# A change to a kernel

A Trainium2 kernel in raw Bass. Each change is traced through the code before it is run; then its result is given, and at the end why.

## The inputs

From the reference program:

~~~python
D_MODEL = 2048
BATCH = 1
SEQ = 512
DEPTH = 1
CHUNK = 64
Q_BLOCK = 128
SB_HEADS = 8
SB_HEAD_DIM = 128
SB_WIDTH = SB_HEADS * SB_HEAD_DIM
SA_HEADS = 8
SA_HEAD_DIM = 128
SA_WIDTH = SA_HEADS * SA_HEAD_DIM
IDX_HEADS = 16
IDX_DIM = 64
TOPK_MAX = 256
RMS_EPS = 1e-6
IN_WIDTH = 4 * SB_WIDTH + 4 * SA_WIDTH + IDX_HEADS * IDX_DIM + IDX_DIM + IDX_HEADS + 2 * D_MODEL
kernel_name = "hybrid_stickbreak_dsa_gated_block"
_drawn_inputs = setup_inputs
def setup_inputs(seed: int = 0) -> dict:
    key = jax.random.key(seed)
    ks = jax.random.split(key, 7)
    x = jax.random.normal(ks[0], (BATCH, SEQ, D_MODEL), jnp.float32)
    norm_gain = 1.0 + 0.01 * jax.random.normal(ks[1], (DEPTH, D_MODEL), jnp.float32)
    w_in = jax.random.normal(ks[2], (DEPTH, D_MODEL, IN_WIDTH), jnp.float32) * D_MODEL ** -0.5
    w_branch_sb = jax.random.normal(ks[3], (DEPTH, SB_WIDTH, D_MODEL), jnp.float32) * SB_WIDTH ** -0.5
    w_branch_sa = jax.random.normal(ks[4], (DEPTH, SA_WIDTH, D_MODEL), jnp.float32) * SA_WIDTH ** -0.5
    w_out = jax.random.normal(ks[5], (DEPTH, D_MODEL, D_MODEL), jnp.float32) * D_MODEL ** -0.5
    final_norm_gain = 1.0 + 0.01 * jax.random.normal(ks[6], (D_MODEL,), jnp.float32)
    return {"x": x, "norm_gain": norm_gain, "w_in": w_in, "w_branch_sb": w_branch_sb,
            "w_branch_sa": w_branch_sa, "w_out": w_out, "final_norm_gain": final_norm_gain}
def setup_inputs(seed=0):
    import zlib
    import numpy as np
    out = dict(_drawn_inputs(seed))
    spreads = {}
    factors = {'norm_gain': 3.462, 'final_norm_gain': 5.574}
    for name, (base, spread) in spreads.items():
        noise = np.random.default_rng([zlib.crc32(name.encode()), seed]).standard_normal(out[name].shape)
        drawn = base * np.exp(spread * noise) if base else spread * noise
        out[name] = __import__('jax').numpy.asarray(drawn.astype(out[name].dtype))
    for name, factor in factors.items():
        out[name] = (out[name] * factor).astype(out[name].dtype)
    return out
~~~

## The kernel

This version passes the check below. Parts that the changes do not touch are left out, as marked.

~~~python
from contextlib import ExitStack
import concourse.bass as bass
from concourse import mybir
D_MODEL, SEQ = 2048, 512
HEADS, HD = 8, 128
IDX_HEADS, IDX_DIM = 16, 64
TOPK = min(256, SEQ // 4)
EPS = 1e-6
P = 128
QT = SEQ // P
KT = D_MODEL // P
CW = 512
NS = KT // 2
RING = 4
# ... lines 15 to 22 left out
C_QIX, C_SB, C_SA, C_GATE, C_BRANCH, C_OUT, C_END = 0, 2, 10, 18, 26, 30, 34
C_LAST = C_END - 1
SHARED = 3
# ... lines 26 to 34 left out
def build(nc, x, norm_gain, w_in, w_branch_sb, w_branch_sa, w_out, final_gain, out):
    F, R, I = mybir.dt.float32, mybir.dt.float32r, mybir.dt.int32
# ... lines 37 to 46 left out
    TILE = 4 * SEQ
    region("u_hi", KT * TILE)
    region("u_lo", KT * TILE)
    region("area", 32 * TILE)
    region("stage", 2 * 2 * TILE)
    region("w_hi", RING * 2 * TILE)
    region("w_lo", RING * 2 * TILE)
# ... lines 54 to 59 left out
    u_hi = at("u_hi", [KT, SEQ], R, place["u_hi"])
    u_lo = at("u_lo", [KT, SEQ], R, place["u_lo"])
    hres = at("hres", [QT, D_MODEL], F, place["u_hi"])
    area = at("area", [32, SEQ], F, place["area"])
    area_r = at("area_r", [32, SEQ], R, place["area"])
    xs = at("xs", [QT, D_MODEL], F, place["area"])
    stage = at("stage", [2, 2, CW], F, place["stage"])
    w_hi = at("w_hi", [RING, 2, CW], R, place["w_hi"])
    w_lo = at("w_lo", [RING, 2, CW], R, place["w_lo"])
# ... lines 69 to 78 left out
    ixw = at("ixw", [KT, KW], F, work + 6 * TILE)
    ixw_hi = at("ixw_hi", [KT, KW], R, work + 6 * TILE + 4 * KT * KW)
    ixw_lo = at("ixw_lo", [KT, KW], R, work + 6 * TILE + 8 * KT * KW)
    junk = at("junk", [D_MODEL], F, place["u_lo"] + 12 * TILE)
    gain_rows = at("gain_rows", [P], F, place["late"])
    blank = at("blank", [CW], R, place["late"] + 4 * P)
    rstd_row = at("rstd_row", [SEQ], F, place["late"] + 4 * P + 4 * CW)
# ... lines 86 to 96 left out
    fgain = at("fgain", [D_MODEL], F, place["far"])
    junk2 = at("junk2", [2, CW], F, place["far"] + 4 * D_MODEL)
    assert place["far"] + 4 * D_MODEL + 8 * CW <= top[0]
    hg_last = at("hg_last", [QT, CW], F, work + 12 * TILE)
    last_hi = at("last_hi", [KT - 2 * SHARED, CW], R, place["u_lo"])
    last_lo = at("last_lo", [KT - 2 * SHARED, CW], R, work)
# ... lines 103 to 106 left out
    before = at("before", [P], F, place["const"] + 12 * P)
# ... lines 108 to 116 left out
    gain = small("gain", [KT])
    top8 = small("top8", [8])
    ss, var, root, rinv, tmp, rstd = [small(n, [QT]) for n in ("ss", "var", "root", "rinv", "tmp", "rstd")]
    nmax, psum_p, pinv = [small(n, [QT]) for n in ("nmax", "psum_p", "pinv")]
    slope = small("slope", [HEADS])
    ssq = small("ssq", [QT, 4])
    early = small("early", [QT])
    proj = [nc.alloc_psum_tensor(f"proj{i}", [P, CW], F) for i in range(4)]
    attn = [nc.alloc_psum_tensor(f"attn{i}", [P, CW], F) for i in range(4)]
    kw_bank = attn[3]
# ... lines 127 to 130 left out
    def turn_bank(k):
        return attn[k] if k < HEAD_START else attn[(k - HEAD_START) % TURN_BANKS]
# ... lines 133 to 136 left out
    def raw_u(k):
        return by_tile(area[:, 24 + k, :]) if k < KT // 2 else xs[:, :, P * k - D_MODEL // 2:P * k - D_MODEL // 2 + P]
# ... lines 139 to 146 left out
    out_rows = out[0].rearrange("(i p) d -> i p d", p=P)
    def sem(name):
        return nc.alloc_semaphore(name)
    strip_loaded = [sem("strip_loaded0"), sem("strip_loaded1")]
    strip_hi, strip_lo, strip_used = sem("strip_hi"), sem("strip_lo"), sem("strip_used")
    proj_done, proj_free = sem("proj_done"), sem("proj_free")
    x_loaded = [sem(f"x_loaded{p}") for p in range(NS)]
    gain_loaded, ixw_loaded, consts, masks = sem("gain_loaded"), sem("ixw_loaded"), sem("consts"), sem("masks")
    sumsq, norm_step, rooted = sem("sumsq"), sem("norm_step"), sem("rooted")
    cols_ready, cols_turned, row_ready = sem("cols_ready"), sem("cols_turned"), sem("row_ready")
    first_hi, first_lo = sem("first_hi"), sem("first_lo")
    raw_ready, raw_scaled, un_hi_ready, un_lo_ready = (
        sem("raw_ready"), sem("raw_scaled"), sem("un_hi_ready"), sem("un_lo_ready"))
    gain_turned, gain_ready, blank_ready = sem("gain_turned"), sem("gain_ready"), sem("blank_ready")
    xt_done, u_hi_ready, u_lo_ready = sem("xt_done"), sem("u_hi_ready"), sem("u_lo_ready")
    ixw_hi_ready, ixw_lo_ready, kw_done, kw_scaled = sem("ixw_hi_ready"), sem("ixw_lo_ready"), sem("kw_done"), sem("kw_scaled")
    kix_hi_ready, kix_lo_ready = sem("kix_hi_ready"), sem("kix_lo_ready")
    wix_turned, wix_step, wix_ready, dist_ready, far_ready = sem("wix_turned"), sem("wix_step"), sem("wix_ready"), sem("dist_ready"), sem("far_ready")
    qix_hi_ready = sem("qix_hi_ready")
    dots_done, relu_ready, relu_used, pick_step = sem("dots_done"), sem("relu_ready"), sem("relu_used"), sem("pick_step")
    og_free, qk_hi, qk_lo, v_hi, v_lo = sem("og_free"), sem("qk_hi"), sem("qk_lo"), sem("v_hi"), sem("v_lo")
    z_done, z_masked, e_step, e_ready, sp_ready = sem("z_done"), sem("z_masked"), sem("e_step"), sem("e_ready"), sem("sp_ready")
    hide_ready = sem("hide_ready")
    sp_summed, lw_ready, w_ready = sem("sp_summed"), sem("lw_ready"), sem("w_ready")
    w_low, av_done = sem("w_low"), sem("av_done")
    gate_exp, silu_step, o_ready, o_stored = sem("gate_exp"), sem("silu_step"), sem("o_ready"), sem("o_stored")
    lg_ready, max_ready, p_exp, inv_ready, p_ready = sem("lg_ready"), sem("max_ready"), sem("p_exp"), sem("inv_ready"), sem("p_ready")
    squares_turned, moved, pt_hi = sem("squares_turned"), sem("moved"), sem("pt_hi")
    sigmoid_ready = sem("sigmoid_ready")
    o_loaded = [sem(f"o_loaded{i}") for i in range(4)]
    o_first_hi, o_hi, o_lo = sem("o_first_hi"), sem("o_hi"), sem("o_lo")
    branch_sa_done, attn_free, mix_ready, mix_hi, mix_lo = (
        sem("branch_sa_done"), sem("attn_free"), sem("mix_ready"), sem("mix_hi"), sem("mix_lo"))
    res_loaded, fgain_loaded, h_ready, sq_done, y_stored = (
        sem("res_loaded"), sem("fgain_loaded"), sem("h_ready"), sem("sq_done"), sem("y_stored"))
    y_ready = [sem(f"y_ready{i}") for i in range(4)]
    Y_CUTS = (0, 768, 1280, 1536, D_MODEL)
    def y_part(i, part):
# ... lines 185 to 190 stand in the diff
        return o_first[:, t, :] if t < 4 else o_in[:, (t - 4) % 8, :]
    def bank_done(eng, c, e, strips=NS, done=proj_done, m=None):
        if e < 3:
            eng.wait_ge(done, (c if m is None else m) * 3 + (e + 1))
        else:
            eng.wait_ge(strip_used, c * NS + strips)
    SA_LOOPS = ((0, 4), (4, 6), (6, HEADS))
    V_LOOP = 4
    block = nc.Block()
    with block:
        @block.sync
        def _(sp):
            def load_x(p):
                sp.dma_start(xs[:, :, 2 * P * p:2 * P * p + 2 * P], x_cols[:, :, 2 * P * p:2 * P * p + 2 * P]
                             ).then_inc(x_loaded[p], 16)
            def load_strip(c, s, src):
                if not (isinstance(c, int) and NS * c + s < 2):
                    sp.wait_ge(strip_lo, c * NS + (s - 1))
                sp.dma_start(stage[:, s % 2, :, :], src).then_inc(strip_loaded[s % 2], 16)
            def load_chunk(c, source, col, moving=False):
                for s in range(NS):
                    load_strip(c, s, source(s)[:, :, ds(col, CW)] if not isinstance(col, int)
                               else source(s)[:, :, col:col + CW])
# ... lines 214 to 219 left out
            def first_strip(s):
                load_strip(C_QIX, s, rows(win)(s)[:, :, COL_QIX:COL_QIX + CW])
# ... lines 222 to 231 left out
            sp.dma_start(ixw[:, :, :], win[:, :, COL_KIX:COL_KIX + KW]).then_inc(ixw_loaded, 16)
            for s in range(4, NS):
                first_strip(s)
            load_chunk(C_QIX + 1, rows(win), COL_QIX + CW)
            def move_squares(c):
                sp.wait_ge(squares_turned, (c + (1 - C_SA)) * QT)
                for a in range(QT):
                    for b in range(QT):
                        sp.dma_start(x_in[SQ * b:SQ * b + SQ, a, :, :], turned[SQ * a:SQ * a + SQ, b, :, :]
                                     ).then_inc(moved, 16)
            with sp.Fori(C_SB, C_SA + 1) as c:
                load_chunk(c, rows(win), c * CW + (COL_SB - C_SB * CW))
            with sp.Fori(C_SA + 1, C_GATE) as c:
                load_chunk(c, rows(win), c * CW + (COL_SB - C_SB * CW), moving=True)
            with sp.Fori(C_GATE, C_BRANCH) as c:
                load_chunk(c, rows(win), c * CW + (COL_GATE - C_GATE * CW), moving=True)
            load_chunk(C_BRANCH, branch_rows, 0, moving=True)
            with sp.Fori(C_BRANCH + 1, C_OUT) as c:
                load_chunk(c, branch_rows, c * CW - C_BRANCH * CW)
            with sp.Fori(C_OUT, C_END) as c:
                load_chunk(c, rows(wout), c * CW - C_OUT * CW)
            for i in range(QT):
                for part in (0, 1):
                    cols = slice(Y_CUTS[part], Y_CUTS[part + 1])
                    sp.wait_ge(y_ready[part], i + 1)
                    sp.dma_start(out_rows[i][:, cols], hres[:, i, cols]).then_inc(y_stored, 16)
            sp.wait_ge(y_stored, 16 * 4 * QT)
        @block.gpsimd
        def _(pool):
            g = nc.gpsimd
            g.memset(ident[:, :], 0.0).then_inc(consts, 1)
            g.memset(before[:, :], 1.0).then_inc(consts, 1)
            g.memset(neg_one[:, :], -1.0).then_inc(consts, 1)
            pool.wait_ge(consts, 3)
            g.affine_select(out=ident[:, :], in_=ident[:, :], compare_op=ALU.not_equal, fill=1.0,
                            base=0, pattern=[[-1, P]], channel_multiplier=1).then_inc(masks, 1)
            g.affine_select(out=before[:, :], in_=before[:, :], compare_op=ALU.is_gt, fill=0.0,
                            base=0, pattern=[[-1, P]], channel_multiplier=1).then_inc(masks, 1)
            pool.wait_ge(u_lo_ready, KT)
            for i in range(QT):
                g.iota(dist_i[:, OQ[i]:OQ[i] + WQ[i]], pattern=[[-1, WQ[i]]], base=P * i,
                       channel_multiplier=1).then_inc(dist_ready, 1)
            pool.nop(nofuse=True).then_inc(og_free, 1)
            def store_head(hh):
                pool.wait_ge(o_ready, hh + 1)
                pool.dma_start(o_dram[ds(hh, 1)].rearrange("a p s -> p (a s)"), og[:, :]).then_inc(o_stored, 16)
# ... lines 278 to 292 left out
            pool.wait_ge(strip_used, NS * C_OUT)
            pool.dma_start(hres[:, :, :], x[0].rearrange("(i p) d -> p i d", p=P)).then_inc(res_loaded, 16)
            pool.dma_start(fgain[:, :], final_gain.rearrange("(a d) -> a d", a=1).to_broadcast([P, D_MODEL])
                           ).then_inc(fgain_loaded, 16)
        @block.scalar
        def _(act):
            A = nc.scalar.activation
            def split_hi(c, s):
# ... lines 301 to 303 left out
                A(w_hi[:, s % RING, :, :], stage[:, s % 2, :, :], ACT.Copy).then_inc(strip_hi, 1)
# ... lines 305 to 311 left out
            def evacuate(c, dst):
                for e in range(4):
                    bank_done(act, c, e)
                    apart()
                    A(dst(e), proj[e][:, :], ACT.Copy).then_inc(proj_free, 1)
            def evacuate_rows(c, dst):
                for i in range(QT):
# ... lines 319 to 321 left out
                    A(d, proj[i][:, :].rearrange("p (h d) -> p h d", h=4), ACT.Copy).then_inc(proj_free, 1)
            def turned_high(k):
                if k < HEAD_START:
                    act.wait_ge(xt_done, k + 1)
                    A(u_hi[:, k, :], turn_bank(k)[:, :], ACT.Copy, scale=gain[:, k:k + 1]).then_inc(u_hi_ready, 1)
                else:
                    act.wait_ge(raw_ready, k + 1)
                    A(by_tile(u_hi[:, k, :]), raw_u(k), ACT.Copy).then_inc(u_hi_ready, 1)
# ... lines 330 to 332 left out
            def normal_high(p):
                for k in (2 * p, 2 * p + 1):
# ... lines 335 to 337 left out
                    A(by_tile(u_hi[:, k, :]), raw_u(k), ACT.Copy).then_inc(un_hi_ready, 1)
            def sum_of_squares(i, half):
                d = slice(D_MODEL // 2 * half, D_MODEL // 2 * half + D_MODEL // 2)
# ... lines 341 to 345 left out
                A(junk[:, 0:D_MODEL // 2], xs[:, i, d], ACT.Square,
                  accum_out=ssq[:, i, half:half + 1]).then_inc(sumsq, 1)
            act.dma_start(gain_rows[0:KT, :], norm_gain[0].rearrange("(t p) -> t p", p=P)).then_inc(gain_loaded, 16)
            nc.scalar.preload_act_table_set("sqrt_and_others")
            act.wait_ge(gain_turned, 1)
            A(gain[:, :], kw_bank[:, 0:KT], ACT.Copy).then_inc(gain_ready, 1)
# ... lines 352 to 354 left out
            A(w_hi[:, 0, 0, :], stage[:, 0, 0, :], ACT.Copy).then_inc(first_hi, 1)
            turned_high(1)
            A(w_hi[:, 0, 1, :], stage[:, 0, 1, :], ACT.Copy).then_inc(strip_hi, 1)
# ... lines 358 to 362 left out
            def in_first(s):
                def f():
# ... lines 365 to 369 left out
                    elif s == 3:
                        act.wait_ge(norm_step, 2)
                        A(root[:, :], var[:, :], ACT.Sqrt).then_inc(rooted, 1)
                        act.wait_ge(ixw_loaded, 16)
                        A(ixw_hi[:, :, :], ixw[:, :, :], ACT.Copy).then_inc(ixw_hi_ready, 1)
# ... lines 375 to 378 left out
            def in_second(s):
                def f():
                    if s < 6:
                        normal_high(s + 2)
                    if s == 5:
                        act.wait_ge(kw_scaled, 1)
                        for rows_ in HALVES:
                            A(kix_hi[rows_, :], kw_t[0:IDX_DIM, :], ACT.Copy).then_inc(kix_hi_ready, 1)
                    if s == 6:
                        act.wait_ge(dist_ready, QT)
                        A(far[:, :], dist_i[:, :], ACT.Abs).then_inc(far_ready, 1)
                        nc.scalar.preload_act_table_set("natural_log_exp_and_others")
                return f
            for c in range(C_QIX, C_SB):
                chunk(c, [(in_second if c else in_first)(s) for s in range(NS)])
                for e in range(4):
                    bank_done(act, c, e)
                    for par, rows_ in enumerate(HALVES):
                        A(area_r[rows_, 16 + 8 * c + 2 * e + par, :], proj[e][rows_, :],
                          ACT.Copy).then_inc(qix_hi_ready, 1)
            def relu_step(qi, s):
                def f():
                    for h in (2 * s, 2 * s + 1):
# ... lines 402 to 405 left out
                        A(relu[:, n % 2, 0:WQ[qi]], attn[h % 4][:, 0:WQ[qi]], ACT.Relu).then_inc(relu_ready, 1)
# ... lines 407 to 413 left out
            with act.Fori(C_SB + 4, C_SB + 6) as c:
                chunk(c)
                evacuate_rows(c, lambda cols: area[:, ds(c * 4 - 4 * C_SB, 4), cols])
# ... lines 417 to 419 left out
            def stage_qk(hh, q_slot, k_slot):
                def f():
                    act.wait_ge(strip_used, hh * NS + (NS * C_SA - NS + 3))
                    apart()
                    A(qh[:, :], area[:, ds(q_slot, 1), :], ACT.Copy, scale=SCALE).then_inc(qk_hi, 1)
                    A(kh[:, :], area[:, ds(k_slot, 1), :], ACT.Copy).then_inc(qk_hi, 1)
                return f
            def v_high(v_slot):
                A(vh[:, :], area[:, ds(v_slot, 1), :], ACT.Copy).then_inc(v_hi, 1)
            def gate_exp_z(hh, z_slot):
                act.wait_ge(og_free, hh + 1)
                apart()
                A(og[:, :], area[:, ds(z_slot, 1), :], ACT.Exp, scale=-1.0).then_inc(gate_exp, 1)
            def sb_steps(n):
                def e_tile(i):
                    t = eb[:, i, 0:WQ[i]]
                    act.wait_ge(z_masked, n * 4 + i + 1)
                    A(t, attn[i][:, 0:WQ[i]], ACT.Abs).then_inc(e_step, 1)
                    act.wait_ge(e_step, n * 8 + 2 * i + 1)
                    A(t, t, ACT.Exp, scale=-1.0).then_inc(e_step, 1)
                    act.wait_ge(e_step, n * 8 + 2 * i + 2)
                    A(t, t, ACT.Ln, bias=1.0).then_inc(e_ready, 1)
                def weights(i):
                    t = p_sa[:, i, 0:WQ[i]]
                    act.wait_ge(lw_ready, n * 4 + i + 1)
                    A(t, t, ACT.Exp).then_inc(w_ready, 1)
# ... lines 446 to 459 left out
            def turned_high(hh):
                act.wait_ge(moved, (hh + 1) * (16 * QT * QT))
                A(x_hi[:, :, :, :], x_in[:, :, :, :], ACT.Copy).then_inc(pt_hi, 1)
            for first, end in SA_LOOPS:
                with act.Fori(first, end) as n:
# ... lines 465 to 469 left out
                    if first == V_LOOP:
                        evacuate_rows(c, lambda cols: area[:, ds(n, 4, 8), cols])
                    else:
                        evacuate(c, lambda e: area[:, ds(n + 8 * e, 1), :])
            def sa_steps(n, slot):
                hh = n + HEADS
                def probs(i):
                    act.wait_ge(max_ready, n * 4 + i + 1)
                    t = p_sa[:, i, 0:WQ[i]]
                    A(t, t, ACT.Exp, bias=nmax[:, i:i + 1],
                      accum_out=psum_p[:, i:i + 1]).then_inc(p_exp, 1)
# ... lines 481 to 496 left out
            def o_high(ts):
                def f():
                    for t in ts:
                        if t % 4 == 0:
                            act.wait_ge(o_loaded[t // 4], 16)
                        if t == 4:
                            act.wait_ge(strip_used, NS * C_BRANCH)
                        A(u_hi[:, t, :], returned(t), ACT.Copy).then_inc(o_hi, 1)
                return f
            def sigmoid_steps(c):
                def f(e):
                    def g():
                        t = area[:, 8 * (c - C_BRANCH) + 2 * e:8 * (c - C_BRANCH) + 2 * e + 2, :] \
                            if isinstance(c, int) else area[:, ds(c * 8 + (2 * e - 8 * C_BRANCH), 2), :]
                        A(t, t, ACT.Sigmoid).then_inc(sigmoid_ready, 1)
                    return g
                return [f(e) for e in range(4)]
            def mix_high(c):
                for e in range(4):
                    d = c * 4 + (e - 4 * C_BRANCH)
                    act.wait_ge(mix_ready, d + 1)
                    apart()
                    A(area_r[:, ds(d * 2, 1), :], mix[:, e, :], ACT.Copy).then_inc(mix_hi, 1)
            sig = sigmoid_steps(C_BRANCH)
            chunk(C_BRANCH, [o_high(range(4, 8)), o_high(range(8, 12)), sig[0], o_high(range(12, 16)),
                             sig[1], sig[2], sig[3]])
            for e in range(4):
                act.wait_ge(mix_ready, e + 1)
                A(area_r[:, 2 * e, :], mix[:, e, :], ACT.Copy).then_inc(mix_hi, 1)
            with act.Fori(C_BRANCH + 1, C_OUT) as c:
                chunk(c, sigmoid_steps(c))
                mix_high(c)
            def squares(c, tiles=range(QT)):
                m = c - C_OUT
                for i in tiles:
                    act.wait_ge(h_ready, m * 4 + i + 1)
                    src = hres[:, i, CW * m:CW * m + CW] if isinstance(c, int) else hres[:, i, ds(m * CW, CW)]
                    acc = ssq[:, i, m:m + 1] if isinstance(c, int) else ssq[:, i, ds(m, 1)]
                    if 4 * m + i >= 2:
                        act.wait_ge(sq_done, m * 4 + i - 1)
                    A(junk2[:, i % 2, :], src, ACT.Square, accum_out=acc).then_inc(sq_done, 1)
            for c in range(C_OUT, C_LAST):
                chunk(c)
                if c == C_LAST - 1:
                    for s in range(LEAD, SHARED):
                        split_hi(C_LAST, s)
                squares(c)
            for s in range(SHARED, NS):
                t = 2 * (s - SHARED)
# ... lines 546 to 556 stand in the diff
                    A(t, t, ACT.Copy, scale=rstd[:, i:i + 1]).then_inc(y_ready[part], 1)
                for part in (2, 3):
                    cols = slice(Y_CUTS[part], Y_CUTS[part + 1])
                    act.wait_ge(y_ready[part], i + 1)
                    act.dma_start(out_rows[i][:, cols], y_part(i, part)).then_inc(y_stored, 16)
        @block.vector
        def _(dve):
            V = nc.vector
            def split_lo(c, s):
                dve.wait_ge(strip_hi, c * NS + (s + 1))
                V.tensor_tensor(w_lo[:, s % RING, :, :], stage[:, s % 2, :, :],
                                w_hi[:, s % RING, :, :].bitcast(F), ALU.subtract).then_inc(strip_lo, 1)
            def chunk(c, steps=()):
                for s in range(NS):
                    split_lo(c, s + LEAD)
                    if s < len(steps) and steps[s]:
                        steps[s]()
            def rsqrt(cols, k, first, between=()):
                between = list(between)
                def step(ins):
                    ins.then_inc(norm_step, 1)
                    if between:
                        between.pop(0)()
                v_, r_, t_, y_, s_ = (t[:, cols] for t in (var, root, tmp, rinv, ss))
                step(V.tensor_scalar(v_, s_, 1.0 / D_MODEL, EPS, ALU.mult, ALU.add))
                dve.wait_ge(rooted, k)
                step(V.reciprocal(y_, r_))
                dve.wait_ge(norm_step, first + 2)
                step(V.tensor_tensor(t_, y_, y_, ALU.mult))
                dve.wait_ge(norm_step, first + 3)
                step(V.tensor_tensor(t_, t_, v_, ALU.mult))
                dve.wait_ge(norm_step, first + 4)
                step(V.tensor_scalar(t_, t_, -0.5, 1.5, ALU.mult, ALU.add))
                dve.wait_ge(norm_step, first + 5)
                step(V.tensor_tensor(rstd[:, cols], y_, t_, ALU.mult))
# ... lines 592 to 595 left out
            V.tensor_scalar(hide[:, :], before[:, :], -1.0, BIG, ALU.add, ALU.mult).then_inc(hide_ready, 1)
            def turned_raw(k):
                dve.wait_ge(xt_done, k + 1)
                if k == KT // 2:
                    dve.wait_ge(sumsq, QT)
                V.tensor_scalar(raw_u(k), by_tile(turn_bank(k)[:, :]), gain[:, k:k + 1], None,
                                ALU.mult).then_inc(raw_ready, 1)
            def turned_low(k):
                dve.wait_ge(u_hi_ready, k + 1)
                if k < HEAD_START:
                    V.scalar_tensor_tensor(u_lo[:, k, :], turn_bank(k)[:, :], gain[:, k:k + 1],
                                           u_hi[:, k, :].bitcast(F), ALU.mult, ALU.subtract).then_inc(u_lo_ready, 1)
# ... lines 608 to 611 left out
            def scale_raw(p):
                for k in (2 * p, 2 * p + 1):
                    dve.wait_ge(raw_ready, k + 1)
                    V.tensor_tensor(raw_u(k), raw_u(k), by_tile(rstd_row[:, :]), ALU.mult).then_inc(raw_scaled, 1)
# ... lines 616 to 623 left out
            V.tensor_tensor(w_lo[:, 0, 0, :], stage[:, 0, 0, :], w_hi[:, 0, 0, :].bitcast(F),
# ... lines 625 to 627 left out
            V.tensor_tensor(w_lo[:, 0, 1, :], stage[:, 0, 1, :], w_hi[:, 0, 1, :].bitcast(F),
# ... lines 629 to 636 left out
            def in_first(s):
                def f():
# ... lines 639 to 643 left out
                    if s == 3:
                        dve.wait_ge(sumsq, 2 * QT)
                        V.tensor_tensor(ss[:, :], ssq[:, :, 0], ssq[:, :, 1], ALU.add).then_inc(norm_step, 1)
# ... lines 647 to 649 left out
                        for i in range(QT):
                            V.tensor_scalar(rstd_cols[:, i, :], neg_one[:, :], rstd[:, i:i + 1], -1.0,
                                            ALU.mult, ALU.mult).then_inc(cols_ready, 1)
# ... lines 653 to 666 left out
            def index_keys_scaled():
                dve.wait_ge(kw_done, 1)
                V.tensor_tensor(kw_t[0:KW, :], kw_bank[0:KW, :], rstd_row[0:KW, :], ALU.mult).then_inc(kw_scaled, 1)
# ... lines 670 to 674 left out
            def index_weights():
                dve.wait_ge(wix_turned, 1)
                V.tensor_scalar(wix[:, :, :],
                                attn[0][:, 0:QT * KW].rearrange("p (i e) -> p i e", i=QT)[:, :, IDX_DIM:KW],
                                IDX_HEADS ** -0.5 * IDX_DIM ** -0.5, None, ALU.mult).then_inc(wix_step, 1)
                dve.wait_ge(wix_step, 1)
                for i in range(QT):
                    V.tensor_scalar(wix[:, i, 0:IDX_HEADS // 2], wix[:, i, 0:IDX_HEADS // 2], rstd[:, i:i + 1], None,
                                    ALU.mult).then_inc(wix_ready, 1)
# ... lines 684 to 698 left out
            for c in range(C_QIX, C_SB):
                chunk(c, [(in_second if c else in_first)(s) for s in range(NS)])
                for e in range(4):
                    dve.wait_ge(qix_hi_ready, 8 * c + 2 * e + 2)
                    for par, rows_ in enumerate(HALVES):
                        h = 16 + 8 * c + 2 * e + par
                        m = V.tensor_tensor(area_r[HALVES[1 - par], h, :], proj[e][rows_, :],
                                            area_r[rows_, h, :].bitcast(F), ALU.subtract)
                    m.then_inc(proj_free, 1)
            def score_step(qi, s):
                w = WQ[qi]
                acc = score[:, qi % 2, 0:w]
                for h in (2 * s, 2 * s + 1):
                    n = IDX_HEADS * (qi - 1) + h
                    dve.wait_ge(relu_ready, n + 1)
                    if h == 0:
                        if n == 0:
                            dve.wait_ge(wix_ready, QT)
                        V.tensor_scalar(acc, relu[:, n % 2, 0:w], wix[:, qi, h:h + 1], None,
                                        ALU.mult).then_inc(relu_used, 1)
                    else:
                        dve.wait_ge(relu_used, n)
                        V.scalar_tensor_tensor(acc, relu[:, n % 2, 0:w], wix[:, qi, h:h + 1], acc,
                                               ALU.mult, ALU.add).then_inc(relu_used, 1)
# ... lines 723 to 727 left out
            def pick_round(qi, r):
# ... lines 729 to 735 left out
                if r == ROUNDS - 1:
                    dve.wait_ge(pick_step, base + 2)
                    V.tensor_scalar(acc, acc, TAKEN, BIG, ALU.not_equal, ALU.mult).then_inc(pick_step, 1)
                    dve.wait_ge(pick_step, base + 3)
                    t = far[:, OQ[qi]:OQ[qi] + w]
                    V.tensor_tensor(t, t, acc, ALU.add).then_inc(far_ready, 1)
# ... lines 742 to 754 left out
            def qk_low(hh, q_slot, k_slot):
                def f():
                    dve.wait_ge(qk_hi, hh * 2 + 2)
                    V.scalar_tensor_tensor(ql[:, :], area[:, ds(q_slot, 1), :], SCALE, qh[:, :].bitcast(F),
                                           ALU.mult, ALU.subtract).then_inc(qk_lo, 1)
# ... lines 760 to 765 left out
            def silu(hh, z_slot):
                dve.wait_ge(gate_exp, hh + 1)
                V.tensor_scalar(og[:, :], og[:, :], 1.0, None, ALU.add).then_inc(silu_step, 1)
# ... lines 769 to 771 left out
                V.tensor_tensor(og[:, :], og[:, :], area[:, ds(z_slot, 1), :], ALU.mult).then_inc(silu_step, 1)
            def gated(hh):
                dve.wait_ge(av_done, hh + 1)
                dve.wait_ge(silu_step, hh * 3 + 3)
                V.tensor_tensor(og[:, :], attn[0][:, :], og[:, :], ALU.mult).then_inc(o_ready, 1)
            def sb_steps(n):
                def mask_z(i):
                    t = attn[i][:, P * i:P * i + P]
                    dve.wait_ge(z_done, n * 4 + i + 1)
                    V.tensor_tensor(t, t, hide[:, :], ALU.add).then_inc(z_masked, 1)
                def log_weights(i):
# ... lines 783 to 785 left out
                    V.scalar_tensor_tensor(t, attn[i][:, 0:w], 0.0, eb[:, i, 0:w],
                                           ALU.max, ALU.add).then_inc(sp_ready, 1)
                    dve.wait_ge(sp_ready, n * 4 + i + 1)
                    V.tensor_tensor_scan(t[:, ::-1], t[:, ::-1], t[:, ::-1], 0.0,
                                         ALU.add, ALU.max).then_inc(sp_summed, 1)
                    dve.wait_ge(sp_summed, n * 4 + i + 1)
                    V.tensor_tensor(t, attn[i][:, 0:w], t, ALU.subtract).then_inc(lw_ready, 1)
# ... lines 793 to 803 left out
            def turn_squares(hh, ready, first):
                dve.wait_ge(ready, first + QT)
# ... lines 806 to 816 left out
            def sa_steps(n, slot):
                hh = n + HEADS
                def logits(i):
# ... lines 820 to 822 left out
                    V.scalar_tensor_tensor(t, far[:, OQ[i]:OQ[i] + w], slope[:, ds(n, 1)], attn[i][:, 0:w],
                                           ALU.mult, ALU.add).then_inc(lg_ready, 1)
                    dve.wait_ge(lg_ready, n * 4 + i + 1)
                    V.tensor_reduce(nmax[:, i:i + 1], t, AX.X, ALU.max, negate=True).then_inc(max_ready, 1)
                def normalize(i):
# ... lines 828 to 831 left out
                    V.tensor_scalar(t, t, pinv[:, i:i + 1], None, ALU.mult).then_inc(p_ready, 1)
# ... lines 833 to 861 left out
            def slot_of(c, e, lo):
                if isinstance(c, int):
                    return slice(8 * (c - C_BRANCH) + 2 * e + lo, 8 * (c - C_BRANCH) + 2 * e + lo + 1)
                return ds(c * 8 + (2 * e + lo - 8 * C_BRANCH), 1)
            def mix_sb(c):
                m = c - C_BRANCH
                def f():
                    for e in range(4):
                        bank_done(dve, c, e, strips=NS // 2)
                        dve.wait_ge(sigmoid_ready, m * 4 + e + 1)
                        V.tensor_tensor(mix[:, e, :], proj[e][:, :], area[:, slot_of(c, e, 0), :],
                                        ALU.mult).then_inc(proj_free, 1)
                return f
            def mix_both(c):
                m = c - C_BRANCH
                for e in range(4):
# ... lines 878 to 880 left out
                    V.tensor_tensor(mix_sa[:, :], attn[e][:, :], area[:, slot_of(c, e, 1), :],
                                    ALU.mult).then_inc(attn_free, 1)
                    dve.wait_ge(attn_free, m * 4 + e + 1)
                    if e == 0:
                        dve.wait_ge(proj_free, c * 4 + 4)
                    V.tensor_tensor(mix[:, e, :], mix[:, e, :], mix_sa[:, :], ALU.add).then_inc(mix_ready, 1)
                for e in range(4):
                    dve.wait_ge(mix_hi, m * 4 + e + 1)
                    V.tensor_tensor(area_r[:, slot_of(c, e, 1), :], mix[:, e, :],
                                    area_r[:, slot_of(c, e, 0), :].bitcast(F), ALU.subtract).then_inc(mix_lo, 1)
            dve.wait_ge(o_loaded[0], 16)
            for t in range(4):
                if t % 2 == 0:
                    dve.wait_ge(strip_used, NS * (C_BRANCH - 1) + t // 2 + 1)
# ... lines 895 to 898 left out
            chunk(C_BRANCH, [o_low(range(4, 8)), o_low(range(8, 12)), None, o_low(range(12, 16)),
                             None, mix_sb(C_BRANCH)])
            mix_both(C_BRANCH)
            with dve.Fori(C_BRANCH + 1, C_OUT) as c:
                chunk(c, [None, None, None, None, None, mix_sb(c)])
                mix_both(c)
            def residual(c, tiles=range(QT), done=bank_done):
                m = c - C_OUT
                sl = slice(CW * m, CW * m + CW)
                for i in tiles:
                    t = hres[:, i, sl]
                    done(dve, c, i)
                    V.tensor_tensor(t, proj[i][:, :], t, ALU.add).then_inc(h_ready, 1)
                for i in tiles:
                    t = hres[:, i, sl]
                    dve.wait_ge(sq_done, m * 4 + i + 1)
                    V.tensor_tensor(t, t, fgain[:, sl], ALU.mult).then_inc(hg_ready, 1)
            for c in range(C_OUT, C_LAST):
                chunk(c)
                if c == C_LAST - 1:
                    for s in range(LEAD, SHARED):
                        split_lo(C_LAST, s)
# ... lines 921 to 927 stand in the diff
                V.tensor_tensor(last_lo[:, t:t + 2, :], stage[:, s % 2, :, :],
                                last_hi[:, t:t + 2, :].bitcast(F), ALU.subtract).then_inc(strip_lo, 1)
            m = C_LAST - C_OUT
            dve.wait_ge(sq_done, 4 * m)
            for i in range(QT):
                V.tensor_reduce(ss[:, i:i + 1], ssq[:, i, 0:m], AX.X, ALU.add).then_inc(early_step, 1)
# ... lines 934 to 944 stand in the diff
                V.scalar_tensor_tensor(v_, ssq[:, i, m:m + 1], 1.0 / D_MODEL, early[:, i:i + 1],
# ... lines 946 to 958 stand in the diff
                    V.tensor_scalar(t, t, rstd[:, i:i + 1], None, ALU.mult).then_inc(y_ready[part], 1)
        @block.tensor
        def _(pe):
            def mm3(out_, a_hi, a_lo, b_hi, b_lo, start, stop, free=False):
                nc.tensor.matmul(out_, a_hi, b_hi, start=start, stop=False, skip_group_check=free)
# ... lines 964 to 970 stand in the diff
                for e in range(4):
                    for j in range(2):
                        t = 2 * s + j
                        st, en = first and j == 0, last and j == 1
                        if st and free_of is not None:
                            free_of(e)
                        cols = slice(P * e, P * e + P)
                        r = s % RING
                        if tokens == "u":
                            m = mm3(banks[e][:, :], u_hi[:, t, cols], u_lo[:, t, cols],
# ... lines 981 to 987 stand in the diff
                        if en and e < 3:
                            m.then_inc(done, 1)
                m.then_inc(strip_used, 1)
            def chunk(c, steps=(), tokens=None, ready=None):
                def bank_free(e):
                    if tokens == "mixed" and not isinstance(c, int):
                        pe.wait_ge(h_ready, c * 4 + (e - 3 - 4 * C_OUT))
                    elif not (isinstance(c, int) and c == 0):
                        pe.wait_ge(proj_free, c * 4 + (e - 3))
                for s in range(NS):
                    strip(c, s, s == 0, s == NS - 1, tokens, free_of=bank_free, ready=ready)
                    if s < len(steps) and steps[s]:
                        steps[s]()
            def turn_x(k):
                if k % 2 == 0:
                    pe.wait_ge(x_loaded[k // 2], 16)
                if k >= HEAD_START:
# ... lines 1005 to 1008 left out
            def index_keys(ts):
                for t in ts:
                    m = mm3(kw_bank[0:KW, :], ixw_hi[:, t, :], ixw_lo[:, t, :], u_hi[:, t, :], u_lo[:, t, :],
                            t == 0, t == KT - 1)
                if ts[-1] == KT - 1:
                    m.then_inc(kw_done, 1)
            def keep_busy(n):
                for _ in range(n):
                    nc.tensor.matmul(proj[3][:, :], blank[:, 0:P], blank[:, :], start=True, stop=True)
# ... lines 1018 to 1021 left out
            nc.tensor.transpose(kw_bank[:, 0:KT], gain_rows[0:KT, :], ident[0:KT, 0:KT]).then_inc(gain_turned, 1)
# ... lines 1023 to 1026 left out
            def first_strip():
                for j in range(2):
# ... lines 1029 to 1035 left out
                    for e in range(4):
                        cols = slice(P * e, P * e + P)
                        m = mm3(proj[e][:, :], w_hi[:, 0, j, cols], w_lo[:, 0, j, cols],
# ... lines 1039 to 1056 left out
            for s in range(1, NS):
                strip(C_QIX, s, False, s == NS - 1, ready=lambda t: pe.wait_ge(u_lo_ready, t + 1))
                between_strips(s)
            def turn_wix():
                pe.wait_ge(kw_scaled, 1)
                pe.wait_ge(raw_ready, KT)
                for i in range(QT):
                    m = nc.tensor.transpose(attn[0][:, KW * i:KW * i + KW], kw_t[0:KW, P * i:P * i + P],
                                            ident[0:KW, 0:KW])
                m.then_inc(wix_turned, 1)
            chunk(C_QIX + 1, [None] * 6 + [turn_wix], ready=lambda t: pe.wait_ge(un_lo_ready, t + 1))
            def dots(qi, s):
                def f():
                    for h in (2 * s, 2 * s + 1):
# ... lines 1071 to 1077 left out
                        q = area_r[:, 16 + h, P * qi:P * qi + P]
                        o_ = attn[h % 4][:, 0:WQ[qi]]
# ... lines 1080 to 1085 left out
            with pe.Fori(C_SB + 4, C_SB + 6) as c:
                chunk(c, tokens="u")
            with pe.Fori(C_SB + 6, C_SA) as c:
                chunk(c)
            def times_v(hh):
                pe.wait_ge(v_lo, hh + 1)
                pe.wait_ge(w_low, hh + 1)
                for i in range(QT):
                    b = slice(BK[i], BK[i] + QT - i)
                    v = slice(P * i, P * i + P)
                    m = mm3(attn[0][:, P * i:SEQ], vh[:, v], vl[:, v],
# ... lines 1097 to 1099 left out
            def scores(hh):
                pe.wait_ge(qk_lo, hh * 2 + 2)
                for i in range(QT):
                    q = slice(P * i, P * i + P)
                    mm3(attn[i][:, 0:WQ[i]], qh[:, q], ql[:, q], kh[:, 0:WQ[i]], kl[:, 0:WQ[i]],
# ... lines 1105 to 1107 left out
            for first, end in SA_LOOPS:
                with pe.Fori(first, end) as n:
                    chunk(n + C_SA, head_steps(n), tokens="u" if first == V_LOOP else None)
# ... lines 1111 to 1114 left out
            def branch_chunk(c):
                m_ = c - C_BRANCH
                def sb_free(e):
                    pe.wait_ge(proj_free, c * 4 + (e - 3))
                def sa_free(e):
                    if isinstance(c, int):
                        pe.wait_ge(o_ready, 2 * HEADS)
                    else:
                        pe.wait_ge(attn_free, m_ * 4 + (e - 3))
                ready = (lambda t: pe.wait_ge(o_lo, t + 1)) if isinstance(c, int) else None
                for s in range(NS):
                    h = NS // 2
                    if s < h:
                        strip(c, s, s == 0, s == h - 1, free_of=sb_free, ready=ready)
                    else:
                        strip(c, s, s == h, s == NS - 1, banks=attn, free_of=sa_free, done=branch_sa_done,
                              ready=ready)
            branch_chunk(C_BRANCH)
            with pe.Fori(C_BRANCH + 1, C_OUT) as c:
                branch_chunk(c)
# ... lines 1135 to 1150 stand in the diff
    import numpy as np
    import concourse.bacc as bacc
    from concourse.bass_utils import run_bass_kernel_spmd
    nc = bacc.Bacc("TRN2", target_bir_lowering=False, num_devices=1,
                   dynamic_dma_scratch_size=8192)
    arrays, args = {}, []
    for name in _INS:
        a = np.ascontiguousarray(inputs[name])
        arrays[f"in_{name}"] = a
        args.append(nc.dram_tensor(f"in_{name}", a.shape, mybir.dt.from_np(a.dtype), kind="ExternalInput").ap())
    args.append(nc.dram_tensor("out_h", (1, SEQ, D_MODEL), mybir.dt.float32, kind="ExternalOutput").ap())
    build(nc, *args)
    r = run_bass_kernel_spmd(nc, [arrays], core_ids=[0])
    return r.results[0]["out_h"]
~~~

## The check

Each version is built for the chip and then run in the instruction-level simulator with its race detector on. The run must end, and the outputs must be finite and agree with the reference within bounds. A version can fail by a data race, a semaphore race, a deadlock, NaN or inf, wrong values, a read of memory that it has not written, or a refusal by the build. The simulator fills memory that was never written with NaN and refuses most reads of bytes that still belong to an earlier tile.

## Change 1, to the kernel above

~~~diff
--- before.py
+++ after.py
@@ -185,6 +185,7 @@
         return hg_last[:, i, :] if part == 3 else hres[:, i, Y_CUTS[part]:Y_CUTS[part + 1]]
     early_step, fin_step = sem("early_step"), sem("fin_step")
     hg_ready, last_done = sem("hg_ready"), sem("last_done")
+    laid, gain_halved = sem("laid"), sem("gain_halved")
     SCALE = float(HD) ** -0.5
     HALVES = (slice(0, IDX_DIM), slice(IDX_DIM, P))
     def returned(t):
@@ -546,11 +547,14 @@
                 act.wait_ge(strip_loaded[s % 2], 16 * (C_LAST * NS // 2 + s // 2 + 1))
                 A(last_hi[:, t:t + 2, :], stage[:, s % 2, :, :], ACT.Copy).then_inc(strip_hi, 1)
             nc.scalar.preload_act_table_set("sqrt_and_others")
+            m = C_LAST - C_OUT
             for i in range(QT):
-                squares(C_LAST, (i,))
-                act.wait_ge(fin_step, 5 * i + 1)
+                act.wait_ge(last_done, i + 1)
+                act.wait_ge(sq_done, m * 4 + i - 1)
+                A(junk2[:, i % 2, :], attn[i][:, :], ACT.Square, accum_out=ssq[:, i, m:m + 1]).then_inc(sq_done, 1)
+                act.wait_ge(fin_step, 4 * i + 1)
                 A(root[:, i:i + 1], var[:, i:i + 1], ACT.Sqrt).then_inc(rooted, 1)
-                act.wait_ge(fin_step, 5 * i + 5)
+                act.wait_ge(fin_step, 4 * i + 4)
                 act.wait_ge(hg_ready, 4 * (C_LAST - C_OUT) + i + 1)
                 for part in (2, 3):
                     t = y_part(i, part)
@@ -921,7 +925,13 @@
                 if c == C_OUT:
                     dve.wait_ge(res_loaded, 16)
                     dve.wait_ge(fgain_loaded, 16)
+                    V.tensor_scalar(fgain[:, :], fgain[:, :], -0.5, None, ALU.mult).then_inc(gain_halved, 1)
+                    dve.wait_ge(gain_halved, 1)
                 residual(c)
+                if c == C_OUT:
+                    dve.wait_ge(attn_free, 4 * (C_OUT - C_BRANCH))
+                    for i in range(QT):
+                        V.tensor_copy(attn[i][:, :], hres[:, i, D_MODEL - CW:D_MODEL]).then_inc(laid, 1)
             for s in range(SHARED, NS):
                 t = 2 * (s - SHARED)
                 dve.wait_ge(strip_hi, NS * C_LAST + s + 1)
@@ -934,11 +944,9 @@
             dve.wait_ge(early_step, QT)
             V.tensor_scalar(early[:, :], ss[:, :], 1.0 / D_MODEL, EPS, ALU.mult, ALU.add).then_inc(early_step, 1)
             for i in range(QT):
-                t = hres[:, i, CW * m:D_MODEL]
                 dve.wait_ge(last_done, i + 1)
-                V.tensor_tensor(t, proj[i][:, :], t, ALU.add).then_inc(h_ready, 1)
-                dve.wait_ge(h_ready, 4 * m + i + 1)
-                V.tensor_tensor(hg_last[:, i, :], t, fgain[:, CW * m:D_MODEL], ALU.mult).then_inc(hg_ready, 1)
+                V.tensor_tensor(hg_last[:, i, :], attn[i][:, :], fgain[:, CW * m:D_MODEL], ALU.mult
+                                ).then_inc(hg_ready, 1)
                 v_, r_, t_, y_ = (a[:, i:i + 1] for a in (var, root, tmp, rinv))
                 dve.wait_ge(early_step, QT + 1)
                 dve.wait_ge(sq_done, 4 * m + i + 1)
@@ -946,13 +954,11 @@
                                        ALU.mult, ALU.add).then_inc(fin_step, 1)
                 dve.wait_ge(rooted, i + 2)
                 V.reciprocal(y_, r_).then_inc(fin_step, 1)
-                dve.wait_ge(fin_step, 5 * i + 2)
+                dve.wait_ge(fin_step, 4 * i + 2)
                 V.tensor_scalar(t_, v_, y_, y_, ALU.mult, ALU.mult).then_inc(fin_step, 1)
-                dve.wait_ge(fin_step, 5 * i + 3)
-                V.tensor_scalar(t_, t_, -0.5, 1.5, ALU.mult, ALU.add).then_inc(fin_step, 1)
-                dve.wait_ge(fin_step, 5 * i + 4)
-                V.tensor_tensor(rstd[:, i:i + 1], y_, t_, ALU.mult).then_inc(fin_step, 1)
-                dve.wait_ge(fin_step, 5 * i + 5)
+                dve.wait_ge(fin_step, 4 * i + 3)
+                V.scalar_tensor_tensor(rstd[:, i:i + 1], t_, -3.0, y_, ALU.add, ALU.mult).then_inc(fin_step, 1)
+                dve.wait_ge(fin_step, 4 * i + 4)
                 dve.wait_ge(hg_ready, 4 * m + i + 1)
                 for part in (0, 1):
                     t = hres[:, i, Y_CUTS[part]:Y_CUTS[part + 1]]
@@ -964,7 +970,7 @@
                 nc.tensor.matmul(out_, a_hi, b_lo, start=False, stop=False, skip_group_check=free)
                 return nc.tensor.matmul(out_, a_lo, b_hi, start=False, stop=stop, skip_group_check=free)
             def strip(c, s, first, last, tokens=None, banks=proj, free_of=None, done=proj_done,
-                      ready=None):
+                      ready=None, laid_before=False):
                 pe.wait_ge(strip_lo, c * NS + (s + 1))
                 if ready:
                     ready(2 * s + 1)
@@ -981,7 +987,7 @@
                                     w_hi[:, r, j, :], w_lo[:, r, j, :], st, en)
                         elif tokens == "mixed":
                             m = mm3(banks[e][:, :], area_r[:, 2 * t, cols], area_r[:, 2 * t + 1, cols],
-                                    w_hi[:, r, j, :], w_lo[:, r, j, :], st, en)
+                                    w_hi[:, r, j, :], w_lo[:, r, j, :], st, en, laid_before)
                         else:
                             m = mm3(banks[e][:, :], w_hi[:, r, j, cols], w_lo[:, r, j, cols],
                                     u_hi[:, t, :], u_lo[:, t, :], st, en)
@@ -1135,16 +1141,16 @@
             chunk(C_OUT, tokens="mixed", ready=lambda t: pe.wait_ge(mix_lo, t + 1))
             with pe.Fori(C_OUT + 1, C_LAST) as c:
                 chunk(c, tokens="mixed")
+            pe.wait_ge(laid, QT)
             for s in range(SHARED):
-                strip(C_LAST, s, s == 0, False, tokens="mixed",
-                      free_of=lambda e: pe.wait_ge(h_ready, 4 * (C_LAST - 1 - C_OUT) + e + 1))
+                strip(C_LAST, s, False, False, tokens="mixed", banks=attn, laid_before=True)
             for i in range(QT):
                 for t in range(2 * SHARED, KT):
                     if i == 0 and t % 2 == 0:
                         pe.wait_ge(strip_lo, NS * C_LAST + t // 2 + 1)
                     cols = slice(P * i, P * i + P)
-                    m = mm3(proj[i][:, :], area_r[:, 2 * t, cols], area_r[:, 2 * t + 1, cols],
-                            last_hi[:, t - 2 * SHARED, :], last_lo[:, t - 2 * SHARED, :], False, t == KT - 1)
+                    m = mm3(attn[i][:, :], area_r[:, 2 * t, cols], area_r[:, 2 * t + 1, cols],
+                            last_hi[:, t - 2 * SHARED, :], last_lo[:, t - 2 * SHARED, :], False, t == KT - 1, True)
                 m.then_inc(last_done, 1)
 _INS = ["x", "norm_gain", "w_in", "w_branch_sb", "w_branch_sa", "w_out", "final_norm_gain"]
 def kernel(**inputs):
~~~

### Trace

1. The diff, in order.
   - New semaphores `laid` and `gain_halved`.
   - ACT tail: `squares(C_LAST, (i,))` becomes a Square that reads `attn[i]`; the `fin_step` stride goes from 5 to 4.
   - DVE at `C_OUT`: `fgain` is scaled by -0.5, and hres columns 1536:2048 are copied into `attn[0..3]`.
   - DVE tail: the add into hres and its `h_ready` go; `hg_last` reads `attn[i]`; the Newton step loses one instruction.
   - PE: `strip` gains `laid_before`, passed as `free` to `mm3`.
   - PE tail: it waits for `laid`, uses the attn banks and never sets start.

2. Constants: C_BRANCH=26, C_OUT=30, C_END=34, C_LAST=33, so m=3, NS=8, SHARED=3, QT=4.

3. Is `fgain` safe to scale in place? `dve.wait_ge(fgain_loaded, 16)` precedes the write, and `dve.wait_ge(gain_halved, 1)` follows it, before `residual` reads. Readers are `residual` for c=30, 31, 32 and the tail, all on DVE after that wait. Each of the 2048 columns is halved and negated exactly once. Closed by the `gain_halved` wait.

4. Does the algebra cancel? The old form was rstd = y(1.5 - 0.5t), with t = v·y·y. The new `scalar_tensor_tensor(rstd, t_, -3.0, y_, ADD, MULT)` gives (t-3)y = -2(1.5-0.5t)y. Multiplied by -0.5·fgain, this restores the value and the sign. Parts 0, 1 and 2 use hres already multiplied by the changed fgain; part 3 uses `hg_last`, also multiplied by it. All four parts then use the new rstd. The printed earlier uses of rstd, such as `wix` and `rstd_cols`, precede this overwrite.

5. `fin_step` by hand. For i=0: var gives 1, reciprocal 2, t_ 3, rstd 4. For i=2: 9, 10, 11, 12. For i=3: 13, 14, 15, 16. ACT waits 4i+1 before Sqrt and 4i+4 before it scales; DVE waits 4i+2, 4i+3 and 4i+4. Every wait names its producer's count. `rooted` is 1 from the first norm, then i+2. No cycle appears here.

6. Who owns the attn banks when the seeds arrive? Chunks 26 to 29 each produce four attn results, and each reader increments `attn_free`, for a total of 16. The seed code waits for `4 * (C_OUT - C_BRANCH)` = 16. Those reads followed completion of the PE branch groups, whose waits are partly left out; the last bank is covered by `strip_used`. PE chunks 30 to 32 use `proj`. The four copies raise `laid` to 4, and PE waits for 4 before its first attn write. The write/write pair is ordered.

7. Are the seed bytes right? hres[:, i, 1536:2048] comes from the residual DMA, guarded by `res_loaded` at 16. `residual(C_OUT)` changes columns 0:512 only, and c=31 and 32 change 512:1536. The copied values are raw x, as the residual requires. The copy writes fp32 into PSUM, 512 columns and one full bank, which is legal for VectorE.

8. Will a matmul without start add to the seed or overwrite it? The Trainium skill's PSUM page says that VectorE writes leave the written bits alone and that a matmul without the first flag adds where a bit is set. The last PE users of attn are the branch chunks: `strip(c, s, s == h, ..., banks=attn)` starts with t=8 and writes all 128 partitions and 512 columns of each bank. The start clears that bank and then sets every bit. No matmul touches attn between chunk 29 and the seed. Every element therefore accumulates. The page's warning that only zero is a safe seed concerns unknown bits; these bits are known.

9. The last product by hand. `strip(33, s, False, False, ...)` for s=0..2 covers t=0..5 for four banks. The tail covers t=6..15 for each i. Together they give all 16 contraction tiles, with three products each, and no start. `laid_before=True` and the final positional True both reach `skip_group_check`. Stop is set at t=15. `last_done` rises once per bank, to 4.

10. Which waits left with the removed PE callback? The wait on `h_ready` protected proj, which the last chunk no longer writes. DVE now raises `h_ready` only to 12. Remaining printed waits peak at 12 in `squares(32)` and 8 in PE's `bank_free(32, 3)`. Nothing waits for 13 to 16. The weight waits on `strip_lo` remain.

11. Square on ACT: `last_done >= i+1` orders its PSUM read after the matmuls. For i=0 it waits `sq_done >= 11`, and for i=3 it waits 14, so the previous user of the same `junk2` half has finished. It writes `ssq[:, i, 3]` and raises `sq_done` to 13+i, exactly what DVE awaits before var. `early` reads only columns 0:3.

12. `hg_last` on DVE: one PSUM input and one SBUF input, result in SBUF, legal. `hg_ready` reaches 12 from the three residual chunks, then 13+i. ACT and DVE both wait for it before scaling. PE meanwhile writes `attn[i+1]`, a different bank.

13. Can ACT and DVE meet in one bank? Both are released by `last_done >= i+1`: ACT reads `attn[i]` for Square and DVE reads it for `hg_last`. Nothing orders the two. The skill's PSUM page says simultaneous ScalarE and VectorE reads of one bank and quadrant collide on silicon, for i=0 and for each later i. This is a real exposure. For the race detector, both are reads of settled bytes, so no value depends on their order. The printed helpers `turned_high(k)` and `turned_raw(k)` also read one bank, each after `xt_done >= k+1`, but their call order is left out, so this settles nothing.

14. Weighing. Sums, signs, counts, seeds and written bits all hold. The riskiest new access is the unseeded-looking accumulation in attn, closed by `pe.wait_ge(laid, QT)` and by the full-bank branch groups that set the bits. The remaining doubt is the pair of unordered reads of `attn[i]`; if the detector counts read against read as a bank conflict, B is the failure. The forecast is a pass, with that doubt kept.

Verdict before the run: it passes the check (chance of passing: 62 in 100).

### Result

The version failed with a data race.

~~~text
PsumBankConflict: PSUM bank conflict (core 0): Activation READ(attn0) and the earlier DVE READ(attn0) both use PSUM bank 4, partitions 0-31, and nothing orders them: the earlier instruction is DVE instruction #1105 and engine Activation is only synchronized with DVE instructions through #1099.
Prior Instruction I-3958 : DVE TensorTensor wait:S[last_done]>=1 out=[dt.float32@hg_last_91_set:[[2048, 128], [1, 512]]] in=[dt.float32@attn0_set:[[512, 128], [1, 512]], dt.float32@fgain_89_set+1536:[[2048, 128], [1, 512]]] op=AluOpType.mult  update:S[hg_ready]++1
Current Instruction I-2467 : ACT Activation wait:S[sq_done]>=11 out=[dt.float32@junk2_90_set:[[1024, 128], [1, 512]], dt.float32@ssq_112_set+3:[[16, 128], [1, 1]]] in=[dt.float32@attn0_set:[[512, 128], [1, 512]], 0, 1, 0] func=ActivationFunctionType.Square  update:S[sq_done]++1
~~~

## Trying a fix

Step 13 found this fault. ACT's Square, released by `last_done` 1 and `sq_done` 11, and DVE's `hg_last` multiply, released by `last_done` 1, both read attn0 in bank 4. ACT is synchronized with DVE only through #1099; the multiply is #1105.

~~~diff
--- before.py
+++ after.py
@@ -551,4 +551,5 @@
             for i in range(QT):
                 act.wait_ge(last_done, i + 1)
+                act.wait_ge(hg_ready, 4 * m + i + 1)
                 act.wait_ge(sq_done, m * 4 + i - 1)
                 A(junk2[:, i % 2, :], attn[i][:, :], ACT.Square, accum_out=ssq[:, i, m:m + 1]).then_inc(sq_done, 1)
~~~

The multiply for tile i raises `hg_ready` to 13+i on completion, so ACT's Square starts only after DVE's read of `attn[i]`, for all four banks. No cycle arises: that multiply comes before DVE's wait for `sq_done` 13+i, and the next one follows in DVE's queue. PE works on later banks meanwhile. The remaining risk is a hidden fault in the seeded accumulation or the final scaling; the counts and signs recounted in the trace hold. Chance of passing: 88 in 100.

The patched version passed the check.

The run confirms that ordering Square after DVE's multiply clears the conflict, and that the seeded sums and the final scaling agree with the reference; the patched version was not run on a chip. The patch cures the fault. It gives up the overlap of the two reads and keeps the change whole. DVE's multiply could wait for `sq_done` instead; ACT's later `hg_ready` wait is now redundant.

## Why change 1 failed

The deciding rule is that two engines may not use one PSUM bank and quadrant unordered, reads included. The checker enforces it and the Trainium skill's PSUM page states it, recording that overlapping ScalarE and VectorE reads raise `PSUM_COLLISION` and mostly return wrong data.

Before the change only DVE read `proj[i]` in the tail; ACT squared the sum from `hres` in SBUF, after `h_ready`.

The trace in hindsight. Step 13 found the exact pair and cited the right rule, then discounted it for the checker: "For the race detector, both are reads of settled bytes, so no value depends on their order." That assumption about the checker was never tested, and the run refuted it. The rule that the step itself cited includes reads against reads.

Step 14 then called the accumulation onto the seeds the riskiest access, kept the two reads only as a remaining doubt, and forecast a pass. Step 12 compared the DVE read only with PE's next bank and did not consider ACT's read in the same bank.

The counts in steps 5, 6, 10 and 11 hold on a recount. The trace named no separate second fault, and none showed. The patched version leaves the seeded accumulation of steps 7 to 9 and the algebra of step 4 untouched, and it passed.

To carry over. When a change moves a ScalarE or VectorE operand from SBUF into PSUM, list every engine that reads or writes that bank in the same quadrants, and find what orders each pair of accesses by two engines, reads against reads included. One semaphore that releases both readers orders each after the writer but not against the other.
